# A change to a kernel

A Trainium2 kernel in Tile for eight cores. Each change is traced through the code before it is run; then its result is given, and at the end why.

## The inputs

From the reference program:

~~~python
D_MODEL = 1024
BATCH = 1
SEQ = 1024
DEPTH = 1
CHUNK = 64
Q_BLOCK = 2 * CHUNK
D_MIX = D_MODEL
ATTN_HEADS = 8
HEAD_DIM = 64
D_ATTN = ATTN_HEADS * HEAD_DIM
D_CONV = D_MIX - D_ATTN
CONV_WIDTH = 3
N_EXPERTS = 32
TOP_K = 4
D_EXPERT = D_MODEL
SWIGLU_LIMIT = 7.0
SWIGLU_ALPHA = 1.702
MOE_BLOCK = 128
N_MOD = 6
EPS = 1e-6
SPLITS = (D_ATTN, 2 * D_ATTN, 3 * D_ATTN, 3 * D_ATTN + ATTN_HEADS,
          3 * D_ATTN + ATTN_HEADS + D_CONV, 3 * D_ATTN + ATTN_HEADS + 2 * D_CONV)
D_IN_PROJ = 3 * D_ATTN + ATTN_HEADS + 3 * D_CONV
kernel_name = "hybrid_fox_shortconv_moe_adaln"
_drawn_inputs = setup_float32
def setup_float32(seed: int = 0) -> dict:
    key = jax.random.key(0)
    ks = jax.random.split(key, 20)
    L, D = DEPTH, D_MODEL
    nrm = jax.random.normal
    return {
        "x": nrm(ks[0], (BATCH, SEQ, D), jnp.float32),
        "c": nrm(ks[1], (BATCH, D), jnp.float32),
        "w_ada": nrm(ks[2], (L, D, N_MOD * D), jnp.float32) * (0.5 * D ** -0.5),
        "b_ada": nrm(ks[3], (L, N_MOD * D), jnp.float32) * 0.01,
        "norm1_w": 1.0 + 0.1 * nrm(ks[4], (L, D), jnp.float32),
        "w_in": nrm(ks[5], (L, D, D_IN_PROJ), jnp.float32) * D ** -0.5,
        "b_forget": 3.0 + 0.5 * nrm(ks[6], (L, ATTN_HEADS), jnp.float32),
        "q_norm_w": 1.0 + 0.1 * nrm(ks[7], (L, HEAD_DIM), jnp.float32),
        "k_norm_w": 1.0 + 0.1 * nrm(ks[8], (L, HEAD_DIM), jnp.float32),
        "conv_w": nrm(ks[9], (L, CONV_WIDTH, D_CONV), jnp.float32) * CONV_WIDTH ** -0.5,
        "attn_out_norm_w": 1.0 + 0.1 * nrm(ks[10], (L, D_ATTN), jnp.float32),
        "conv_out_norm_w": 1.0 + 0.1 * nrm(ks[11], (L, D_CONV), jnp.float32),
        "w_out": nrm(ks[12], (L, D_MIX, D), jnp.float32) * D_MIX ** -0.5,
        "norm2_w": 1.0 + 0.1 * nrm(ks[13], (L, D), jnp.float32),
        "w_router": nrm(ks[14], (L, D, N_EXPERTS), jnp.float32) * D ** -0.5,
        "b_router": nrm(ks[15], (L, N_EXPERTS), jnp.float32) * 0.01,
        "w_gate_up": nrm(ks[16], (L, N_EXPERTS, D, 2 * D_EXPERT), jnp.float32) * D ** -0.5,
        "b_gate_up": nrm(ks[17], (L, N_EXPERTS, 2 * D_EXPERT), jnp.float32) * 0.01,
        "w_down": nrm(ks[18], (L, N_EXPERTS, D_EXPERT, D), jnp.float32) * D_EXPERT ** -0.5,
        "b_down": nrm(ks[19], (L, N_EXPERTS, D), jnp.float32) * 0.01,
    }
def setup_float32(seed=0):
    import zlib
    import numpy as np
    out = dict(_drawn_inputs(seed))
    spreads = {}
    factors = {'b_ada': 3.027,
     'q_norm_w': 3.563,
     'k_norm_w': 3.945,
     'b_router': 6.101,
     'b_gate_up': 29.273,
     'b_down': 35.677}
    for name, (base, spread) in spreads.items():
        noise = np.random.default_rng([zlib.crc32(name.encode()), seed]).standard_normal(out[name].shape)
        drawn = base * np.exp(spread * noise) if base else spread * noise
        out[name] = __import__('jax').numpy.asarray(drawn.astype(out[name].dtype))
    for name, factor in factors.items():
        out[name] = (out[name] * factor).astype(out[name].dtype)
    return out
def setup_inputs():
    return {k: jnp.asarray(v).astype(jnp.bfloat16) for k, v in setup_float32(0).items()}
~~~

## The kernel

This version passes the check below. Parts that the changes do not touch are left out, as marked.

~~~python
from contextlib import ExitStack
import concourse.bass as bass
from concourse import dve_ops, mybir
from concourse.kernels.custom_comms.mesh import tile_mesh_allgather_device
from concourse.replica_groups import get_cc_xor_peer_info
BF = mybir.dt.bfloat16
F32 = mybir.dt.float32
I32 = mybir.dt.int32
ACTF = mybir.ActivationFunctionType
OP = mybir.AluOpType
AX = mybir.AxisListType
ET = mybir.EngineType
RG = [list(range(8))]
EPS = 1e-6
M8 = ("core_a", "core_b", "hbm")
NBK = 3
CH = 128 * NBK
NJ = 3
NB9 = NBK * NJ
def input_shard_spec():
    return {
        "w_ada": (None, None, M8),
        "b_ada": (None, M8),
        "b_forget": (None, M8),
        "conv_w": (None, None, M8),
        "w_gate_up": (None, M8, None, None),
        "b_gate_up": (None, M8, None),
        "w_down": (None, M8, None, None),
        "b_down": (None, M8, None),
    }
def kernel(tc, ins, outs):
    nc = tc.nc
    V, S, G, T = nc.vector, nc.scalar, nc.gpsimd, nc.tensor
# ... lines 34 to 36 left out
    def dep(a, b):
        tc.add_manual_dep(
            a.ins, b.ins.name,
            mybir.DependencyInfo(mybir.DependencyClass.Sync, mybir.DependencyReason.DATA),
            reason="throttle",
        )
    with es:
        es.enter_context(tc.manual_schedule())
        cp = es.enter_context(tc.sbuf_pool(name="const", bufs=1))
        wp = es.enter_context(tc.sbuf_pool(name="wts", bufs=1))
        pp = es.enter_context(tc.psum_pool(name="ps", bufs=1))
        dp = es.enter_context(tc.tile_pool(name="dr", bufs=1, space=bass.MemoryType.DRAM))
        def ps(name, shape=(128, 512), dt=F32, bufs=8):
            return pp.tile(list(shape), dt, name=name, tag="ps", bufs=bufs)
        hg = dp.tile([1024, 1024], BF, name="hg")
        acc = [dp.tile([1024 + CH, 512], BF, name=f"acc{c}") for c in range(2)]
        pW = tc.sbuf_pool(name="pW", bufs=1, side="right")
        pw = pW.__enter__()
        wout = pw.tile([128, 8, 1024], BF, name="wout")
        pO = tc.sbuf_pool(name="pO", bufs=1)
        po_ = pO.__enter__()
        xT = po_.tile([128, 8, 1024], BF, name="xT")
        wpj = po_.tile([128, 8, 392], BF, name="wpj")
        wps = po_.tile([128, 8, 392], BF, name="wps")
        pA = tc.sbuf_pool(name="pA", bufs=1)
        pa = pA.__enter__()
        wada = pa.tile([128, 8, 768], BF, name="wada")
        xt = []
        def xload(t):
            xt.append(pa.tile([128, 1024], BF, name=f"x{t}", tag="xt", bufs=5))
            nc.sync.dma_start(out=xt[t][:], in_=x[0, t * 128:(t + 1) * 128, :])
        c8 = cp.tile([8, 128], BF, name="c8")
        vA = cp.tile([14, 128], BF, name="vA")
        vB = cp.tile([16, 128], BF, name="vB")
        vC = cp.tile([96, 128], BF, name="vC")
        vD = cp.tile([2, 64], BF, name="vD")
        def rows(dst, src, eng=nc.scalar):
            return eng.dma_start(out=dst, in_=src.rearrange("o (k p) -> (o k) p", p=128))
        rows(c8[:], ins["c"][:, :])
# ... lines 76 to 87 left out
        def win_load(c0, off):
            nc.sync.dma_start(out=wpj[:, :, c0:c0 + 64], in_=win[:, :, bass.ds(pid * 64 + off, 64)])
# ... lines 90 to 93 left out
        ident = cp.tile([128, 128], BF, name="ident")
        G.memset(ident[:], 1.0)
        G.affine_select(out=ident[:], in_=ident[:], pattern=[[-1, 128]], compare_op=OP.is_equal, fill=0.0, base=0, channel_multiplier=1)
        ones = cp.tile([128, 128], BF, name="ones")
        V.memset(ones[:], 1.0)
        ones32 = cp.tile([128, 128], F32, name="ones32")
        V.memset(ones32[:], 1.0)
        u_inc = cp.tile([128, 128], F32, name="u_inc")
        G.memset(u_inc[:], 1.0)
        G.affine_select(out=u_inc[:], in_=u_inc[:], pattern=[[1, 128]], compare_op=OP.is_ge, fill=0.0, base=0, channel_multiplier=-1)
        mask_qk = cp.tile([128, 128], BF, name="mask_qk")
        G.memset(mask_qk[:], 0.0)
        G.affine_select(out=mask_qk[:], in_=mask_qk[:], pattern=[[-1, 128]], compare_op=OP.is_ge, fill=-30000.0, base=0, channel_multiplier=1)
        mask_kq = cp.tile([128, 128], BF, name="mask_kq")
        G.memset(mask_kq[:], 0.0)
        G.affine_select(out=mask_kq[:], in_=mask_kq[:], pattern=[[1, 128]], compare_op=OP.is_ge, fill=-30000.0, base=0, channel_multiplier=-1)
        def shift(base, name):
            m = cp.tile([128, 128], BF, name=name)
            G.memset(m[:], 1.0)
            G.affine_select(out=m[:], in_=m[:], pattern=[[-1, 128]], compare_op=OP.is_equal, fill=0.0, base=base, channel_multiplier=1)
            return m
# ... lines 115 to 118 left out
        u_str = cp.tile([128, 128], BF, name="u_str")
        V.tensor_tensor(u_str[:], u_inc[:], ident[:], OP.subtract)
        iota_q = cp.tile([128, 128], BF, name="iota_q")
        G.iota(iota_q[:], [[1, 128]], base=0, channel_multiplier=0, allow_small_or_imprecise_dtypes=True)
        iota_p = cp.tile([128, 1], F32, name="iota_p")
        G.iota(iota_p[:], [[0, 1]], base=0, channel_multiplier=1, allow_small_or_imprecise_dtypes=True)
        iota_9 = cp.tile([128, NB9], BF, name="iota_9")
        G.iota(iota_9[:], [[1, NB9]], base=0, channel_multiplier=0, allow_small_or_imprecise_dtypes=True)
        iota_r = cp.tile([128, 24], BF, name="iota_r")
        G.iota(iota_r[:], [[0, 3], [128, 8]], base=0, channel_multiplier=0, allow_small_or_imprecise_dtypes=True)
        segm = cp.tile([128, 4, 8], F32, name="segm")
        V.memset(segm[:], 1.0)
        V.memset(segm[:, :, 0:1], 0.0)
        v4 = cp.tile([128, 8], F32, name="v4")
        V.memset(v4[:], 3e38)
        qkw = cp.tile([66, 1], F32, name="qkw")
        V.memset(qkw[:], 1.0)
        dump = cp.tile([128, NB9], F32, name="dump")
# ... lines 137 to 139 left out
        def rsqrt_pair(d0, s0, d1, s1, scale):
            va = cp.tile([128, 2], F32, name="nv_p")
            aa = cp.tile([128, 2], F32, name="na_p")
# ... lines 143 to 152 left out
        def rsqrt(dst, src, n, scale):
            nt_n[0] += 1
            i = nt_n[0]
            v = cp.tile([128, n], F32, name=f"nv_{i}")
            a = cp.tile([128, n], F32, name=f"na_{i}")
# ... lines 158 to 166 left out
        def cols(src, n, m, name):
            p = ps("pvec", (128, 128), BF)
            T.transpose(p[0:m, 0:n], src, ident[0:n, 0:n])
            d = cp.tile([m, n], F32, name=name)
            V.tensor_copy(out=d[:], in_=p[0:m, 0:n])
            return d
        cpz = ps("pc", (128, 8), BF)
        T.transpose(cpz[:], c8[:], ident[0:8, 0:8])
        sil = cp.tile([128, 8], BF, name="sil")
        ce = cp.tile([128, 8], F32, name="ce")
# ... lines 177 to 186 left out
        modsh = cp.tile([128, 6], F32, name="modsh")
        V.tensor_tensor(modsh[:], mps[:], vtA[:, 8:14], OP.add)
        moda = cp.tile([128, 8, 6], F32, name="moda")
# ... lines 190 to 192 left out
        a1 = cp.tile([128, 8], F32, name="a1")
        a2 = cp.tile([128, 8], F32, name="a2")
        v16 = cp.tile([128, 56], BF, name="v16")
        ss = cp.tile([128, 8], F32, name="ss")
        rs = cp.tile([128, 8], F32, name="rs")
        def xstep(t):
            onv = t in (3, 6)
            junk = pa.tile([128, 1024], BF, name="junk", tag=f"junk{onv}", bufs=1)
# ... lines 201 to 214 left out
        V.tensor_copy(out=v16[:, 0:48], in_=mod)
        V.tensor_copy(out=v16[:, 48:56], in_=a2[:])
        for c0, off in ((193, 1544), (257, 2056), (321, 2568)):
            win_load(c0, off)
        bf_b = cp.tile([128, 1], BF, name="bf_b")
        cwb = cp.tile([128, 3, 64], BF, name="cwb")
        xown = pw.tile([128, 1024], BF, name="xown")
        brow = cp.tile([1, 32], BF, name="brow")
        wr = cp.tile([128, 8, 32], BF, name="wr")
# ... lines 224 to 230 left out
        def pf(dst, src):
            d = nc.sync.dma_start(out=dst, in_=src)
            if len(hist) >= depth[0]:
                dep(d, hist[-depth[0]])
            hist.append(d)
            if small:
                a, b = small.pop(0)
                nc.sync.dma_start(out=a, in_=b)
        def gsrc(e, k):
            return ins["w_gate_up"][0, e, k * 128:(k + 1) * 128, :]
        def dsrc(e, k):
            return ins["w_down"][0, e, k * 128:(k + 1) * 128, :]
        wgu, wdn = {}, {}
        def load_expert(e, wgu_only=False, wdn_only=False):
            if not wdn_only:
                g_ = wp.tile([128, 8, 2048], BF, name=f"wgu{e}", tag="wgu", bufs=2)
                wgu[e] = [g_[:, k, :] for k in range(8)]
                load_slabs(e, range(8), ())
            if not wgu_only:
                d_ = wp.tile([128, 8, 1024], BF, name=f"wdn{e}", tag="wdn", bufs=2)
                wdn[e] = [d_[:, k, :] for k in range(8)]
                load_slabs(e, (), range(2) if e == 1 else range(8))
        def load_slabs(e, gk, dk):
            for h in range(2):
                for k in gk:
                    hs = slice(h * 512, (h + 1) * 512)
                    pf(wgu[e][k].rearrange("p (g f) -> p g f", g=2)[:, :, hs], gsrc(e, k).rearrange("p (g f) -> p g f", g=2)[:, :, hs])
            for k in dk:
                pf(wdn[e][k][:, :], dsrc(e, k))
# ... lines 260 to 263 left out
        zt = pw.tile([128, 1024], BF, name="zt")
# ... lines 265 to 272 left out
        def bcast_mm(c0):
            out_ = []
            for h in range(2):
                p = ps("pb", (128, 4, 128))
                for k in range(4):
                    c = c0 + 4 * h + k
                    T.matmul(p[:, k, :], lhsT=v16[:, c:c + 1].broadcast_to([128, 128]), rhs=ident[:], start=True, stop=True, skip_group_check=True)
                out_.append(p)
            return out_
        def bcast(c0, o, eng):
            for h, p in enumerate(bcast_mm(c0)):
                eng(o[:, h * 512:(h + 1) * 512], p[:].rearrange("p a b -> p (a b)"))
        def vcopy(o, i):
            V.tensor_copy(out=o, in_=i)
        g1b = pw.tile([128, 1024], BF, name="g1b")
        a2b = pw.tile([128, 1024], BF, name="a2b")
        sh2b = pw.tile([128, 1024], BF, name="sh2b")
        def scale_w(c0, c1):
            for k in range(8):
                if k % 2:
                    S.activation(wps[:, k, c0:c1], wpj[:, k, c0:c1], ACTF.Copy, scale=a1[:, k:k + 1])
                else:
                    V.tensor_scalar(wps[:, k, c0:c1], wpj[:, k, c0:c1], a1[:, k:k + 1], None, OP.mult)
        bias = po_.tile([128, 385], F32, name="bias")
        def bias_mm(c0, c1):
            p = ps("pbias")
            for k in range(8):
                T.matmul(p[:, 0:c1 - c0], lhsT=v16[:, k:k + 1].broadcast_to([128, 128]), rhs=wpj[:, k, c0:c1], start=(k == 0), stop=(k == 7))
            S.copy(bias[:, c0:c1], p[:, 0:c1 - c0])
        qkv = po_.tile([128, 8, 193], F32, name="qkv")
        sq = po_.tile([128, 8, 128], BF, name="sq")
        ssq = cp.tile([128, 8, 2], F32, name="ssq")
        dmy = cp.tile([128, 1], F32, name="dmy")
        hp = [slice(2 * i, 2 * i + 2) for i in range(4)]
        def proj(hh):
            pv = ps("pv", (128, 2, 256))
            for t in range(2):
                tt = 2 * hh + t
                for k in range(8):
                    T.matmul(pv[:, t, 0:193], lhsT=xT[:, k, tt * 128:(tt + 1) * 128], rhs=wps[:, k, 0:193], start=(k == 0), stop=(k == 7), skip_group_check=True)
            return pv
        def proj_evac(hh, pv):
            for t in range(2):
                tt = 2 * hh + t
                V.scalar_tensor_tensor(qkv[:, tt, :], pv[:, t, 0:193], rs[:, tt:tt + 1], bias[:, 0:193], OP.mult, OP.add)
            S.activation(sq[:, hp[hh], :], qkv[:, hp[hh], 0:128], ACTF.Square)
        def sq_sum(hh):
            V.tensor_reduce(ssq[:, hp[hh], :].rearrange("p a b -> p (a b)"), sq[:, hp[hh], :].rearrange("p a (g d) -> p (a g) d", d=64), AX.X, OP.add)
# ... lines 321 to 342 left out
        pA.__exit__(None, None, None)
        pB = tc.sbuf_pool(name="pB", bufs=1)
        pb = pB.__enter__()
        zf = cp.tile([128, 8], F32, name="zf")
        lf = cp.tile([128, 8], F32, name="lf")
        bf32 = cp.tile([128, 1], F32, name="bf32")
        V.tensor_copy(out=bf32[:], in_=bf_b[:])
        V.tensor_scalar(zf[:], qkv[:, :, 192], bf32[:], -1.0, OP.add, OP.mult)
        S.activation(lf[:], zf[:], ACTF.Softplus)
        sq_sum(3)
        rq = cp.tile([128, 8, 2], F32, name="rq")
        rsqrt(rq[:].rearrange("p a b -> p (a b)"), ssq[:].rearrange("p a b -> p (a b)"), 16, 1.0 / 64)
        qtok = pb.tile([128, 8, 68], BF, name="qtok")
        ktok = pb.tile([128, 8, 68], BF, name="ktok")
        vaug = pb.tile([128, 8, 65], BF, name="vaug")
# ... lines 358 to 360 left out
        G.tensor_copy(out=vaug[:, :, 0:64], in_=qkv[:, :, 128:192])
# ... lines 362 to 364 left out
        lfp = cp.tile([128, 8], F32, name="lfp")
# ... lines 366 to 368 left out
        ncum = cp.tile([128, 8], F32, name="ncum")
        kaug = pb.tile([68, 1024], BF, name="kaug")
        qaug = pb.tile([68, 1024], BF, name="qaug")
        cv = pb.tile([128, 8, 192], BF, name="cv")
        def conv_proj(hh):
            pv = ps("pc2", (128, 2, 256))
            for t in range(2):
                tt = 2 * hh + t
                for k in range(8):
                    T.matmul(pv[:, t, 0:192], lhsT=xT[:, k, tt * 128:(tt + 1) * 128], rhs=wps[:, k, 193:385], start=(k == 0), stop=(k == 7), skip_group_check=True)
            for t in range(2):
                tt = 2 * hh + t
                S.activation(cv[:, tt, :], pv[:, t, 0:192], ACTF.Copy, scale=rs[:, tt:tt + 1])
        conv_proj(0)
        conv_proj(1)
        conv_proj(2)
        conv_proj(3)
        S.activation(dmy[:], lf[:, 0:1], ACTF.Exp)
        pq = ps("pq", (128, 8, 128), BF)
        for t in range(8):
            T.transpose(pq[0:66, t, :], qtok[:, t, 0:66], ident[:])
        pcum = ps("pcum", (128, 8))
        T.matmul(pcum[:], lhsT=u_inc[:], rhs=lf[:], start=True, stop=False)
        T.matmul(pcum[:], lhsT=ones32[:], rhs=lfp[:], start=False, stop=True)
        V.tensor_copy(out=ncum[:], in_=pcum[:])
        V.tensor_copy(out=ktok[:, :, 64], in_=ncum[:])
        V.tensor_tensor(ktok[:, :, 65], ncum[:], ktok[:, :, 64], OP.subtract)
        pqf = pq[0:66].rearrange("p a b -> p (a b)")
        V.tensor_scalar(qaug[0:66, 0:512], pqf[:, 0:512], qkw[:], None, OP.mult)
        S.activation(qaug[0:66, 512:1024], pqf[:, 512:1024], ACTF.Copy, scale=qkw[:])
        pk = ps("pk", (128, 8, 128), BF)
        pkf = pk[0:68].rearrange("p a b -> p (a b)")
        for t in range(8):
            T.transpose(pk[0:68, t, :], ktok[:, t, :], ident[:])
        S.copy(kaug[:, 512:1024], pkf[:, 512:1024])
        V.tensor_copy(out=kaug[:, 0:512], in_=pkf[:, 0:512])
        zc = pb.tile([128, 8, 64], BF, name="zc")
        zw = [pb.tile([128, 8, 64], BF, name=f"zw{j}") for j in range(3)]
        def conv_elem():
            G.tensor_tensor(cv[:, :, 64:192], cv[:, :, 64:192], bias[:, 257:385].unsqueeze(1).broadcast_to([128, 8, 128]), OP.add)
            G.tensor_tensor(zc[:], cv[:, :, 64:128], cv[:, :, 128:192], OP.mult)
            for j in range(3):
                G.tensor_tensor(zw[j][:], zc[:], cwb[:, j:j + 1, :].broadcast_to([128, 8, 64]), OP.mult)
            G.tensor_tensor(cv[:, :, 0:64], cv[:, :, 0:64], bias[:, 193:257].unsqueeze(1).broadcast_to([128, 8, 64]), OP.add)
        wr2 = cp.tile([128, 8, 32], BF, name="wr2")
        rbias = cp.tile([128, 32], F32, name="rbias")
        bu1 = cp.tile([128, 64], F32, name="bu1")
        def router_bias():
            prb = ps("prb", (128, 32))
            for k in range(8):
                T.matmul(prb[:], lhsT=v16[:, 24 + k:25 + k].broadcast_to([128, 128]), rhs=wr[:, k, :], start=(k == 0), stop=False)
            T.matmul(prb[:], lhsT=ones[0:1, :], rhs=brow[:], start=False, stop=True)
            S.copy(rbias[:], prb[:])
            G.tensor_tensor(wr2[:], wr[:], a2[:].unsqueeze(2).broadcast_to([128, 8, 32]), OP.mult)
        def wout_scale(eng, kr):
            for k in kr:
                eng.tensor_tensor(wout[:, k, :], wout[:, k, :], g1b[:], OP.mult)
        def warm(n, w=512):
            pw_ = ps("pwarm")
            for _ in range(n):
                T.matmul(pw_[:, 0:w], lhsT=ones[:], rhs=g1b[:, 0:w], start=True, stop=True)
        m2 = cp.tile([128, 4, 2], F32, name="m2")
        mx = cp.tile([128, 8], F32, name="mx")
        ptA = pb.tile([128, 2688], BF, name="ptA")
        pt = [ptA[:, 0:1024], ptA[:, 1024:1920], ptA[:, 1920:2688]] + [pb.tile([128, 1024 - 128 * j], BF, name=f"pt{j}")[:] for j in range(3, 8)]
        send = pb.tile([128, 8, 64], BF, name="send")
        sendc = pb.tile([128, 8, 64], BF, name="sendc")
        rec = pw.tile([128, 8, 64], BF, name="rec")
        recc = pw.tile([128, 8, 64], BF, name="recc")
        def pass1(i):
            for c in range(i // 4 + 1):
                w = min(512, (i + 1) * 128 - c * 512)
                diag = (i // 4) == c
                p = ps("ps1")
                T.matmul(p[:, 0:w], lhsT=qaug[0:66, i * 128:(i + 1) * 128], rhs=kaug[0:66, c * 512:c * 512 + w], start=True, stop=not diag, skip_group_check=True)
                if diag:
                    T.matmul(p[:, w - 128:w], lhsT=ident[:], rhs=mask_qk[:], start=False, stop=True, skip_group_check=True)
                V.tensor_reduce(mx[:, i:i + 1] if i < 4 else m2[:, i - 4, c:c + 1], p[:, 0:w], AX.X, OP.max)
        def mkdiag(c):
            hs = slice(4 * c, 4 * c + 4)
            if c:
                V.tensor_reduce(mx[:, hs], m2[:], AX.X, OP.max)
            V.tensor_scalar(qtok[:, hs, 66], mx[:, hs], -1.0, None, OP.mult)
            V.scalar_tensor_tensor(qtok[:, hs, 67], mx[:, hs], -1.0, qtok[:, hs, 66], OP.mult, OP.subtract)
            p = ps("pmt", (128, 4, 128), BF)
            for t in range(4):
                T.transpose(p[0:4, t, :], qtok[:, 4 * c + t, 64:68], ident[:])
            V.tensor_copy(out=qaug[64:68, c * 512:(c + 1) * 512], in_=p[0:4].rearrange("p a b -> p (a b)"))
        def pass2(c):
            for j in range(8):
                q0 = max(j * 128, c * 512)
                q1 = (c + 1) * 512
                if q0 >= q1:
# ... lines 462 to 464 left out
                diag = q0 == j * 128
                T.matmul(p[:, 0:w], lhsT=kaug[:, j * 128:(j + 1) * 128], rhs=qaug[:, q0:q1], start=True, stop=not diag, skip_group_check=True)
                if diag:
                    T.matmul(p[:, 0:128], lhsT=ident[:], rhs=mask_kq[:], start=False, stop=True, skip_group_check=True)
                S.activation(pt[j][:, q0 - 128 * j:q1 - 128 * j], p[:, 0:w], ACTF.Exp)
        def pvmm(c):
            po = ps("po", (128, 4, 128))
            for t in range(4):
                i = 4 * c + t
                for j in range(i + 1):
                    T.matmul(po[:, t, 0:65], lhsT=pt[j][:, (i - j) * 128:(i - j + 1) * 128], rhs=vaug[:, j, :], start=(j == 0), stop=(j == i), skip_group_check=True)
            return po
        def pv_out(c, po):
            rl = cp.tile([128, 4], F32, name="rl", tag="rl", bufs=2)
            V.reciprocal(rl[:], po[:, :, 64])
            V.tensor_tensor(send[:, 4 * c:4 * c + 4, :], po[:, :, 0:64], rl[:].unsqueeze(2).broadcast_to([128, 4, 64]), OP.mult)
        wout_scale(G, (4, 5, 6))
        with tc.collective(replica_groups=RG, shared_outs=[rec[:], recc[:]], sems=2) as cc:
            def a2a(q, dst, src):
                inc = cc.remote_dma_broadcast_einops(dst[:], src[:], remote_sem=cc.sems[q], rearrange="R P S F -> S P R F")
                cc.wait_inc(cc.sems[q], inc, acquire=[dst[:]])
# ... lines 486 to 500 left out
            py = ps("py", (128, 8, 64))
            T.matmul(py[:], lhsT=ident[:], rhs=zw[2][:], start=True, stop=False, skip_group_check=True)
            T.matmul(py[:], lhsT=sh1m[:], rhs=zw[1][:], start=False, stop=False, skip_group_check=True)
            T.matmul(py[:], lhsT=sh2m[:], rhs=zw[0][:], start=False, stop=False, skip_group_check=True)
            T.matmul(py[:, 1:8, :], lhsT=xs1m[:], rhs=zw[1][:, 0:7, :], start=False, stop=False, skip_group_check=True)
            T.matmul(py[:, 1:8, :], lhsT=xs2m[:], rhs=zw[0][:, 0:7, :], start=False, stop=True, skip_group_check=True)
            V.tensor_tensor(sendc[:], py[:], cv[:, :, 0:64], OP.mult)
            a2a(0, recc, sendc)
# ... lines 509 to 516 left out
        g2s = cp.tile([128, 8], F32, name="g2s")
        bdg = cp.tile([128, 32], F32, name="bdg")
        V.tensor_scalar(g2s[:], v16[:, 40:48], 1.0 / 1.702, None, OP.mult)
        for e in range(4):
            V.tensor_tensor(bdg[:, 8 * e:8 * e + 8], vtC[:, 64 + 8 * e:72 + 8 * e], v16[:, 40:48], OP.mult)
        bcast(48, a2b, S.copy)
        pB.__exit__(None, None, None)
        pO.__exit__(None, None, None)
        pL3 = es.enter_context(tc.sbuf_pool(name="pL3", bufs=1, reuse_waits="tile"))
        wgu[2] = [pL3.tile([128, 2048], BF, name=f"wgu2_{k}")[:] for k in range(8)]
        pP = tc.sbuf_pool(name="post", bufs=1)
        pp_ = pP.__enter__()
        x1 = pp_.tile([128, 1024], F32, name="x1")
        s3 = cp.tile([128, 2], F32, name="s3")
        x1b = cp.tile([128, 1024], BF, name="x1b")
        j2 = pp_.tile([128, 8, 64], BF, name="j2")
        j3 = pp_.tile([128, 1024], BF, name="j3")
        mxT = pp_.tile([128, 8, 128], BF, name="mxT")
        h2T = pp_.tile([128, 8, 128], BF, name="h2T")
        r2 = [cp.tile([128, 1], F32, name=f"r2{a}") for a in range(2)]
        ss2 = [cp.tile([128, 1], F32, name=f"ss2{a}") for a in range(2)]
        pbl = bcast_mm(24)
        def turn_in(src):
            pmx = ps("pmx", (128, 4, 128), BF)
            for b in range(4):
                T.transpose(pmx[:, b, :], src[:].rearrange("p a b -> p (a b)")[:, 128 * b:128 * b + 128], ident[:])
            return pmx
        def project(a, h):
            p = ps(f"pw{a}{h}")
            for k in range(4):
                T.matmul(p[:], lhsT=mxT[:, 4 * a + k, :], rhs=wout[:, 4 * a + k, h * 512:(h + 1) * 512], start=(k == 0), stop=(k == 3))
            return p
        wrec = cp.tile([128, 8, 16], F32, name="wrec")
        cB = tc.collective(replica_groups=RG, shared_outs=[wrec[:], hg[:]], sems=2)
        cc = cB.__enter__()
        h2 = pp_.tile([128, 1024], BF, name="h2")
        h2f = [pp_.tile([128, 512], F32, name=f"h2f{h}") for h in range(2)]
        pm1 = turn_in(recc)
        warm(9)
        S.activation(j2[:], recc[:], ACTF.Square, accum_out=ss2[1][:])
        pm0 = turn_in(rec)
        S.activation(j2[:], rec[:], ACTF.Square, accum_out=ss2[0][:])
        for i, p in enumerate(pbl):
            S.copy(sh2b[:, i * 512:(i + 1) * 512], p[:].rearrange("p a b -> p (a b)"))
# ... lines 561 to 567 left out
        for h in range(2):
            hs = slice(h * 512, (h + 1) * 512)
            pwc, pwa = pws[h]
            V.scalar_tensor_tensor(x1[:, hs], pwc[:], r2[1][:], xown[:, hs], OP.mult, OP.add)
            V.scalar_tensor_tensor(x1b[:, hs], pwa[:], r2[0][:], x1[:, hs], OP.mult, OP.add)
            S.activation(j3[:, hs], x1b[:, hs], ACTF.Square, accum_out=s3[:, h:h + 1])
            G.tensor_tensor(h2f[h][:], x1b[:, hs], a2b[:, hs], OP.mult)
            p = ps("ph", (128, 4, 128), BF)
            for k in range(4):
                T.transpose(p[:, k, :], x1b[:, (4 * h + k) * 128:(4 * h + k + 1) * 128], ident[:])
            ph.append(p)
        V.tensor_copy(out=h2T[:, 0:4, :], in_=ph[0][:])
        S.copy(h2T[:, 4:8, :], ph[1][:])
        s3s = cp.tile([128, 1], F32, name="s3s")
        V.tensor_tensor(s3s[:], s3[:, 0:1], s3[:, 1:2], OP.add)
        r3 = cp.tile([128, 1], F32, name="r3")
# ... lines 584 to 587 left out
        lg = cp.tile([128, 32], F32, name="lg")
        V.scalar_tensor_tensor(lg[:], plg[:], r3[:], rbias[:], OP.mult, OP.add)
        v8 = cp.tile([128, 8], F32, name="v8")
        V.max(v8[:], lg[:])
        V.tensor_copy(out=v4[:, 0:4], in_=v8[:, 0:4])
        nv1 = cp.tile([128, 1], F32, name="nv1")
        V.tensor_scalar(nv1[:], v8[:, 0:1], -1.0, None, OP.mult)
        lgr = cp.tile([128, 32], F32, name="lgr")
        V.match_replace(lgr[:], v4[:], lg[:], 3e38)
        wsend = cp.tile([128, 8, 16], F32, name="wsend")
        msk = cp.tile([128, 32], BF, name="msk")
        S.activation(h2f[1][:], h2f[1][:], ACTF.Copy, scale=r3[:])
        G.tensor_tensor(h2[:, 512:1024], h2f[1][:], sh2b[:, 512:1024], OP.add)
        V.tensor_scalar(msk[:], lgr[:], 1e38, None, OP.is_ge)
        ex = cp.tile([128, 32], F32, name="ex")
        S.activation(ex[:], lg[:], ACTF.Exp, bias=nv1[:])
        S.activation(dmy[:], ex[:, 0:1], ACTF.Silu)
        ppl = ps("ppl", (128, 2, 32))
        T.matmul(ppl[:, 0, :], lhsT=u_str[:], rhs=msk[:], start=True, stop=True, skip_group_check=True)
        T.matmul(ppl[:, 1, :], lhsT=ones[:], rhs=msk[:], start=True, stop=True, skip_group_check=True)
        wsum = cp.tile([128, 1], F32, name="wsum")
        exm = cp.tile([128, 32], F32, name="exm")
        V.scalar_tensor_tensor(exm[:], ex[:], 1.0, msk[:], OP.mult, OP.mult, accum_out=wsum[:])
        V.tensor_copy(out=wsend[:, :, 4:8], in_=msk[:].rearrange("p (s e) -> p s e", e=4))
        V.reciprocal(wsum[:], wsum[:])
        V.tensor_copy(out=wsend[:, :, 8:12], in_=ppl[:, 0, :].rearrange("p (s e) -> p s e", e=4))
        V.tensor_copy(out=wsend[:, :, 12:16], in_=ppl[:, 1, :].rearrange("p (s e) -> p s e", e=4))
# ... lines 615 to 622 left out
        pW.__exit__(None, None, None)
        pL = es.enter_context(tc.sbuf_pool(name="pL", bufs=1, side="right", reuse_waits="tile"))
        mp = es.enter_context(tc.sbuf_pool(name="moe", bufs=1, reuse_waits="tile"))
        wdn[2] = [pL.tile([128, 1024], BF, name=f"wdn2_{k}")[:] for k in range(8)]
        tot = cp.tile([128, 4, 8], F32, name="tot")
        V.tensor_copy(out=tot[:], in_=wrec[:, :, 12:16].rearrange("p r e -> p e r"))
        inc = cp.tile([128, 4, 8], F32, name="inc")
        V.tensor_tensor_scan(inc[:].rearrange("p a b -> p (a b)"), segm[:].rearrange("p a b -> p (a b)"), tot[:].rearrange("p a b -> p (a b)"), 0.0, OP.mult, OP.add)
        pos = cp.tile([128, 4, 8], F32, name="pos")
        qf = cp.tile([128, 4, 8], BF, name="qf")
        bf = cp.tile([128, 4, 8], F32, name="bfk")
        bi = cp.tile([128, 4, 8], I32, name="bi")
        bfb = cp.tile([128, 4, 8], BF, name="bfb")
        whi = cp.tile([128, 4, 8], BF, name="whi")
        wlo = cp.tile([128, 4, 8], BF, name="wlo")
        wkv = wrec[:, :, 0:4].rearrange("p r e -> p e r")
        V.tensor_copy(out=whi[:], in_=wkv)
# ... lines 640 to 643 left out
        V.tensor_copy(out=bf[:], in_=bi[:])
# ... lines 645 to 647 left out
        cnt = cp.tile([128, 5 + 4 * NJ], F32, name="cnt")
        cnti = cp.tile([128, 5 + 4 * NJ], I32, name="cnti")
        def counts():
            V.tensor_copy(out=cnt[:, 0:4], in_=inc[:, :, 7])
            for j in range(NJ):
                V.tensor_scalar(cnt[:, 4 + 4 * j:8 + 4 * j], cnt[:, 0:4], -float(CH * j), 1.0, OP.add, OP.max)
            V.tensor_reduce(cnt[:, 4 + 4 * NJ:], cnt[:, 0:4], AX.X, OP.max)
            V.tensor_scalar(cnt[:, 4:4 + 4 * NJ], cnt[:, 4:4 + 4 * NJ], float(CH), None, OP.min)
            V.tensor_copy(out=cnti[:], in_=cnt[:])
        gidx, sidx, roww = {}, {}, {}
        def tables(es_, between=None):
            n, e0 = len(es_), es_[0]
            ohs = []
            vals = mp.tile([128, n * 8, 5, NB9], BF, name="vals", tag=f"vals{n}", bufs=1)
            ev = slice(e0, e0 + n)
            def flat(t):
                return t[:, ev, :].rearrange("p a b -> p (a b)").unsqueeze(2).broadcast_to([128, n * 8, NB9])
            asel = vals[:, :, 4, :]
            V.tensor_tensor(asel, iota_9[:].unsqueeze(1).broadcast_to([128, n * 8, NB9]), flat(bfb), OP.is_equal)
            for e in es_:
                oh = mp.tile([128, 8, 128], BF, name="oh", tag="yr" if n == 1 else "oh", bufs=3)
                V.tensor_tensor(oh[:], iota_q[:].unsqueeze(1).broadcast_to([128, 8, 128]), qf[:, e, :].unsqueeze(2).broadcast_to([128, 8, 128]), OP.is_equal)
                ohs.append(oh)
            V.tensor_scalar(vals[:, :, 0, :], asel, iota_p[:], None, OP.mult)
            V.tensor_tensor(vals[:, :, 1, :], asel, iota_r[:, 0:n * 8].unsqueeze(2).broadcast_to([128, n * 8, NB9]), OP.mult)
            for v, srcv in ((2, whi), (3, wlo)):
                V.tensor_tensor(vals[:, :, v, :], asel, flat(srcv), OP.mult)
            if between:
                between()
            pidx = ps("pidx", (128, n, 5 * NB9))
            for q in range(n):
                for r in range(8):
                    T.matmul(pidx[:, q, :], lhsT=ohs[q][:, r, :], rhs=vals[:, 8 * q + r, :, :].rearrange("p a b -> p (a b)"), start=(r == 0), stop=(r == 7), skip_group_check=True)
            return pidx
        def tables_out(es_, pidx, sfx=""):
            n = len(es_)
            tb = mp.tile([128, n, 5, NB9], F32, name="tb", tag=f"tb{n}", bufs=1)
            V.tensor_copy(out=tb[:].rearrange("p a b c -> p a (b c)"), in_=pidx[:])
            tok = cp.tile([128, n, NB9], F32, name=f"tok{es_[0]}{sfx}")
            V.tensor_tensor(tok[:], tb[:, :, 0, :], tb[:, :, 1, :], OP.add)
            sf = cp.tile([128, n, NB9], F32, name=f"sf{es_[0]}{sfx}")
            V.tensor_scalar(sf[:], tb[:, :, 4, :], -1.0, 1.0, OP.mult, OP.add)
            gi = cp.tile([128, n, NB9], I32, name=f"gidx{es_[0]}{sfx}")
            V.tensor_copy(out=gi[:], in_=tok[:])
            rw = cp.tile([128, n, NB9], F32, name=f"roww{es_[0]}{sfx}")
            V.tensor_tensor(rw[:], tb[:, :, 2, :], tb[:, :, 3, :], OP.add)
            V.tensor_tensor(sf[:], sf[:], dump[:].unsqueeze(1).broadcast_to([128, n, NB9]), OP.mult)
            si = cp.tile([128, n, NB9], I32, name=f"sidx{es_[0]}{sfx}")
            V.tensor_tensor(si[:], sf[:], tok[:], OP.add)
            for q, e in enumerate(es_):
                gidx[e], sidx[e], roww[e] = gi[:, q, :], si[:, q, :], rw[:, q, :]
        XTb = [mp.tile([128, 8, CH], BF, name="XT")] * 2
        act = mp.tile([128, 8, CH], BF, name="act")
        yT = mp.tile([128, 8, CH], BF, name="yT")
        sb = [mp.tile([128, CH], BF, name=f"sb{i}") for i in range(3)]
        ub = [mp.tile([128, CH], BF, name=f"ub{i}") for i in range(3)]
        bc1024 = nc.gpsimd.to_reg(1023)
        bcacc = nc.gpsimd.to_reg(1023 + CH)
        gins = {}
        def gather(e, j):
            xgs = []
            for b in range(NBK):
                i = NBK * j + b
                xg = mp.tile([128, 1024], BF, name="xg", tag="xg" if j == 0 else "yr", bufs=3)
                gins[b] = G.indirect_dma_start(out=xg[:], out_offset=None, in_=hg[:], in_offset=bass.IndirectOffsetOnAxis(ap=gidx[e][:, i:i + 1], axis=0), bounds_check=bc1024, oob_is_err=False)
                xgs.append(xg)
            return xgs
        def spread(e, xgs, br, act_only=False):
            XT = XTb[e % 2]
            for b in br:
                p = ps("pxg", (128, 8, 128), BF)
                for k in range(8):
                    T.transpose(p[:, k, :], xgs[b][:, k * 128:(k + 1) * 128], ident[:])
                if b == 1 and not act_only:
                    V.tensor_copy(out=XT[:, :, b * 128:(b + 1) * 128], in_=p[:])
                elif b == 2 and act_only:
                    S.copy(XT[:, 0:4, b * 128:(b + 1) * 128], p[:, 0:4, :])
                    V.tensor_copy(out=XT[:, 4:8, b * 128:(b + 1) * 128], in_=p[:, 4:8, :])
                else:
                    S.copy(XT[:, :, b * 128:(b + 1) * 128], p[:])
        def regs(e, j):
            shp = []
            for eng, E in ((T, ET.PE), (S, ET.Activation), (V, ET.DVE)):
                ci = 4 + 4 * j + e
                v = nc.values_load(cnti[0:1, ci:ci + 1], engines=[E], min_val=1, max_val=CH, skip_runtime_bounds_check_because="the counts are clamped to 1..CH before they are stored")
                r = eng.shape_register(4 * j + e)
                eng.move_shape([r], [[(1, v)]])
                shp.append(r)
            return shp
        def gateup(e, shp, hr):
            rp, ra, rv = shp
            XT = XTb[e % 2]
            for h in hr:
                pg_ = ps("pgate")
                pu_ = ps("pup")
                for k in range(8):
                    T.matmul(pg_[:, 0:CH].shape_from_register(rp), lhsT=wgu[e][k][:, h * 128:(h + 1) * 128], rhs=XT[:, k, :].shape_from_register(rp), start=(k == 0), stop=(k == 7))
                for k in range(8):
                    T.matmul(pu_[:, 0:CH].shape_from_register(rp), lhsT=wgu[e][k][:, 1024 + h * 128:1024 + (h + 1) * 128], rhs=XT[:, k, :].shape_from_register(rp), start=(k == 0), stop=(k == 7))
                s_ = sb[h % 3]
                u_ = ub[h % 3]
                gc = 16 * e + h
                V.tensor_scalar(s_[:].shape_from_register(rv), pg_[:, 0:CH].shape_from_register(rv), vtC[:, gc:gc + 1], 7.0, OP.add, OP.min)
                S.activation(s_[:].shape_from_register(ra), s_[:].shape_from_register(ra), ACTF.Silu, scale=1.702)
                V.tensor_scalar(u_[:].shape_from_register(rv), pu_[:, 0:CH].shape_from_register(rv), bu1[:, gc + 8:gc + 9], -6.0, OP.add, OP.max)
                V.tensor_scalar(u_[:].shape_from_register(rv), u_[:].shape_from_register(rv), 8.0, None, OP.min)
                if h:
                    glu(h - 1, rv)
            glu(hr[-1], rv)
        def glu(h, rv):
            V.custom_op(dve_ops.TENSOR_MUL_SAT, out=act[:, h, :].shape_from_register(rv), in0=ub[h % 3][:].shape_from_register(rv), in1=sb[h % 3][:].shape_from_register(rv), s0=3e38, s1=-3e38)
        def down(e, shp, dr):
            rp, ra, rv = shp
            for d in dr:
                p = ps("pdn")
                for h in range(8):
                    T.matmul(p[:, 0:CH].shape_from_register(rp), lhsT=wdn[e][h][:, d * 128:(d + 1) * 128], rhs=act[:, h, :].shape_from_register(rp), start=(h == 0), stop=(h == 7))
                bd = 8 * e + d
                S.activation(yT[:, d, :].shape_from_register(ra), p[:, 0:CH].shape_from_register(ra), ACTF.Identity, bias=bdg[:, bd:bd + 1], scale=g2s[:, d:d + 1])
        def warm_x(n):
            pw_ = ps("pwarm")
            for _ in range(n):
                T.matmul(pw_[:], lhsT=ident[:], rhs=x1b[:, 0:512], start=True, stop=True)
        last = {0: [], 1: []}
        tick = cp.tile([1, 1], F32, name="tick")
        def scatter(e, j, cr, rows=None):
            now = {c: [] for c in cr}
            n = 4 * len(cr)
            pt = [None] * NBK
            def turn(b, ds_):
                if pt[b] is None:
                    pt[b] = ps("pyt", (128, 8, 128), BF)
                for d in ds_:
                    T.transpose(pt[b][:, d, :], yT[:, 4 * cr[0] + d, b * 128:(b + 1) * 128], ident[:])
            if rows is not None:
                for b in range(NBK):
                    turn(b, range(n - 1))
            for b in range(NBK):
                i = NBK * j + b
                turn(b, range(n) if rows is None else (n - 1,))
                p = pt[b]
                yr = rows[:, b, :] if rows is not None else mp.tile([128, 1024], BF, name="yr", tag="yr", bufs=3)
                pf_ = p[:].rearrange("p a b -> p (a b)")[:, 0:n * 128]
                if b == 1:
                    S.activation(yr[:, 0:n * 128], pf_, ACTF.Copy, scale=roww[e][:, i:i + 1])
                else:
                    V.tensor_scalar(yr[:, 0:n * 128], pf_, roww[e][:, i:i + 1], None, OP.mult)
                for q, c in enumerate(cr):
                    d_ = G.indirect_dma_start(out=acc[c][:], out_offset=bass.IndirectOffsetOnAxis(ap=sidx[e][:, i:i + 1], axis=0), in_=yr[:, q * 512:(q + 1) * 512], in_offset=None, bounds_check=bcacc, oob_is_err=True, compute_op=OP.add)
                    for o in last[c]:
                        dep(d_, o)
                    if j == 0:
                        for o in now[c]:
                            tc.declare_no_dep(d_.ins, o.ins, reason="the blocks of one expert hold different tokens, and empty slots have rows of their own")
                        now[c].append(d_)
                if len(cr) == 1:
                    m_ = G.memset(tick[:], 0.0)
            if j == 0:
                last.update(now)
        counts()
        shp = regs(0, 0)
        p0 = tables((0,))
        tables_out((0,), p0)
        def more(e, j):
            xo = gather(e, j)
            spread(e, xo, range(NBK))
            shj = regs(e, j)
            gateup(e, shj, range(8))
            down(e, shj, range(8))
            scatter(e, j, (0, 1))
        def refill(e):
            for k in range(8):
                G.dma_start(out=wgu[0][k], in_=gsrc(e, k))
                G.dma_start(out=wdn[0][k], in_=dsrc(e, k))
        own = dict(wgu), dict(wdn), dict(gidx), dict(sidx), dict(roww)
        eng5 = [ET.PE, ET.Activation, ET.DVE, ET.Pool]
        cmax = nc.values_load(cnti[0:1, 4 + 4 * NJ:5 + 4 * NJ], engines=eng5, min_val=0, max_val=1024, skip_runtime_bounds_check_because="a count of the 1024 tokens")
        with tc.If(cmax > CH):
            G.memset(yT[:], 0.0)
            for e in range(4):
                ctot = nc.values_load(cnti[0:1, e:e + 1], engines=eng5, min_val=0, max_val=1024, skip_runtime_bounds_check_because="a count of the 1024 tokens")
                with tc.If(ctot > CH):
                    if e:
                        refill(e)
                        wgu[e], wdn[e] = wgu[0], wdn[0]
                        tables_out((e,), tables((e,)), "o")
                    more(e, 1)
                    with tc.If(ctot > 2 * CH):
                        more(e, 2)
            refill(0)
        wgu, wdn, gidx, sidx, roww = own
        xgs = gather(0, 0)
        load_slabs(1, (), (2,))
        dep(hist[-1], gins[0])
        load_slabs(1, (), range(3, 8))
        load_slabs(2, range(8), range(8))
        G.memset(yT[:], 0.0)
        def first():
            spread(0, xgs, (0, 1, 2), True)
        p1 = tables((1, 2, 3), first)
        tables_out((1, 2, 3), p1)
        xgs = gather(1, 0)
        for e in range(3):
            gateup(e, shp, range(8))
            if e == 0:
                load_expert(3, wgu_only=True)
            spread(e + 1, xgs, (0, 1))
            down(e, shp, range(8))
            if e == 0:
                load_expert(3, wdn_only=True)
            spread(e + 1, xgs, (2,))
            shp = regs(e + 1, 0)
            if e < 2:
                xgs = gather(e + 2, 0)
            scatter(e, 0, (0, 1))
        pf4 = wp.tile([128, 16384], BF, name="pf4", tag="wgu", bufs=2)
        FP = [(256 * q, 256) for q in range(4)]
        part = [pf4[:, 8 * a:8 * (a + w)].rearrange("p (r f) -> p r f", f=w) for a, w in FP]
        fin = [pf4[:, 8192 + 8 * a:8192 + 8 * (a + w)].rearrange("p (r f) -> p r f", f=w) for a, w in FP]
        G.memset(pf4[:, 8192:], 0.0)
        ob = mp.tile([128, 1024], BF, name="ob", tag="xg", bufs=3)
        with tc.collective(replica_groups=RG, shared_outs=[pf4[:]], sems=8) as cc:
            def exchange(c, qs):
                m_ = G.memset(tick[:], 0.0)
                for o in last[c]:
                    dep(m_, o)
                for q in qs:
                    a, w = FP[q]
                    inc = cc.remote_dma_broadcast_einops(part[q], acc[c][0:1024, a % 512:a % 512 + w], remote_sem=cc.sems[q], rearrange="R (S p) f -> S p R f")
                    cc.wait_inc(cc.sems[q], inc, acquire=[part[q]])
            def total(q):
                a, w = FP[q]
                p = ps("pcmb")
                T.matmul(p[:, 0:w], lhsT=ident[:], rhs=x1b[:, a:a + w], start=True, stop=False)
                for r in range(8):
                    T.matmul(p[:, 0:w], lhsT=ident[:], rhs=part[q][:, r, :], start=False, stop=(r == 7))
                (vcopy, S.copy)[q % 2](ob[:, a:a + w], p[:, 0:w])
                (vcopy, S.copy)[1 - q % 2](fin[q][:, 0, :], p[:, 0:w])
            def to_first(send, recv):
                for arm in tc.SwitchCoreId([ET.Pool], n=128):
                    rank = arm.logical % 8
                    if rank:
                        a, w = FP[send]
                        to = get_cc_xor_peer_info(arm.logical, rank)
                        cc.remote_dma(fin[send][:, rank, :], ob[:, a:a + w], remote_sem=cc.sems[4 + send], pid=to.peer_pid, routing_id=to.peer_routing_id, dma_engine_mask=to.peer_dma_mask)
                    else:
                        inc = sum(bin(get_cc_xor_peer_info(arm.logical + r, r).peer_dma_mask).count("1") for r in range(1, 8))
                        for q in recv:
                            cc.wait_inc(cc.sems[4 + q], inc, acquire=[fin[q][:, 1:8, :]])
            def store(q):
                a, w = FP[q]
                with tc.If(pid == 0):
                    nc.sync.dma_start(out=out[0][:, a:a + w].rearrange("(r p) f -> p r f", p=128), in_=fin[q])
            gateup(3, shp, range(8))
            zz = wp.tile([128, 16384], BF, name="zz", tag="wgu", bufs=2)
            rows = [zz[:, 1536 * c:1536 * (c + 1)].rearrange("p (b f) -> p b f", f=512) for c in range(2)]
            down(3, shp, range(0, 5))
            scatter(3, 0, (0,), rows[0])
            exchange(0, (0, 1))
            down(3, shp, range(5, 8))
            scatter(3, 0, (1,), rows[1])
            exchange(1, (2, 3))
            warm_x(6)
            total(0)
            to_first(0, ())
            total(1)
            to_first(1, (0, 1))
            store(0)
            store(1)
            warm_x(4)
            total(2)
            to_first(2, (2,))
            store(2)
            total(3)
            to_first(3, (3,))
            store(3)
~~~

## The check

Each version is built for the chip and then run in the instruction-level simulator with its race detector on. The run must end, and the outputs must be finite and agree with the reference within bounds. A version can fail by a data race, a semaphore race, a deadlock, NaN or inf, wrong values, a read of memory that it has not written, or a refusal by the build. The simulator fills memory that was never written with NaN and refuses most reads of bytes that still belong to an earlier tile. Tile gives a tile its slot at its first write; tiles of one tag take their slots in the order in which the code first writes them, while other ready work may be reordered; a deadlock over slots is found when the kernel is built. The race detector takes semaphore waits and drains, with what follows from them, as order. Queue order serves between TensorE's matmuls and transposes, except in the row-tile case below; on another engine it does not order a compute instruction's write after an earlier compute instruction's read, whatever the distance. It also counts as data races, when nothing orders them, two engines on one PSUM bank and 32-partition quadrant, reads included; two matmuls from different row tiles of one tiling mode into one bank and quadrant; and two Pool instructions in which different Q7 cores both read or both write the same 16 partitions, the cores being counted from each operand's start partition. A wait on an engine's compute instruction covers its earlier compute instructions. Most reads of SBUF or PSUM bytes last written under another tensor's name are refused, padding included.

## Change 1, to the kernel above

~~~diff
--- before.py
+++ after.py
@@ -770,23 +770,15 @@
                 T.matmul(pw_[:], lhsT=ident[:], rhs=x1b[:, 0:512], start=True, stop=True)
         last = {0: [], 1: []}
         tick = cp.tile([1, 1], F32, name="tick")
-        def scatter(e, j, cr, rows=None):
+        def scatter(e, j, cr):
             now = {c: [] for c in cr}
             n = 4 * len(cr)
-            pt = [None] * NBK
-            def turn(b, ds_):
-                if pt[b] is None:
-                    pt[b] = ps("pyt", (128, 8, 128), BF)
-                for d in ds_:
-                    T.transpose(pt[b][:, d, :], yT[:, 4 * cr[0] + d, b * 128:(b + 1) * 128], ident[:])
-            if rows is not None:
-                for b in range(NBK):
-                    turn(b, range(n - 1))
             for b in range(NBK):
                 i = NBK * j + b
-                turn(b, range(n) if rows is None else (n - 1,))
-                p = pt[b]
-                yr = rows[:, b, :] if rows is not None else mp.tile([128, 1024], BF, name="yr", tag="yr", bufs=3)
+                p = ps("pyt", (128, 8, 128), BF)
+                for d in range(n):
+                    T.transpose(p[:, d, :], yT[:, 4 * cr[0] + d, b * 128:(b + 1) * 128], ident[:])
+                yr = mp.tile([128, 1024], BF, name="yr", tag="yr", bufs=3)
                 pf_ = p[:].rearrange("p a b -> p (a b)")[:, 0:n * 128]
                 if b == 1:
                     S.activation(yr[:, 0:n * 128], pf_, ACTF.Copy, scale=roww[e][:, i:i + 1])
@@ -800,8 +792,6 @@
                         for o in now[c]:
                             tc.declare_no_dep(d_.ins, o.ins, reason="the blocks of one expert hold different tokens, and empty slots have rows of their own")
                         now[c].append(d_)
-                if len(cr) == 1:
-                    m_ = G.memset(tick[:], 0.0)
             if j == 0:
                 last.update(now)
         counts()
@@ -841,11 +831,19 @@
         dep(hist[-1], gins[0])
         load_slabs(1, (), range(3, 8))
         load_slabs(2, range(8), range(8))
+        for b in range(1, NBK):
+            G.memset(act[:, :, b * 128:b * 128 + 1], 0.0)
         G.memset(yT[:], 0.0)
         def first():
             spread(0, xgs, (0, 1, 2), True)
         p1 = tables((1, 2, 3), first)
         tables_out((1, 2, 3), p1)
+        cb = cp.tile([128, NBK], F32, name="cb")
+        cbi = cp.tile([128, NBK], I32, name="cbi")
+        for b in range(NBK):
+            V.tensor_scalar(cb[:, b:b + 1], cnt[:, 3:4], -128.0 * b, 1.0, OP.add, OP.max)
+        V.tensor_scalar(cb[:], cb[:], 128.0, None, OP.min)
+        V.tensor_copy(out=cbi[:], in_=cb[:])
         xgs = gather(1, 0)
         for e in range(3):
             gateup(e, shp, range(8))
@@ -898,14 +896,61 @@
                 a, w = FP[q]
                 with tc.If(pid == 0):
                     nc.sync.dma_start(out=out[0][:, a:a + w].rearrange("(r p) f -> p r f", p=128), in_=fin[q])
+            bsh = []
+            for b in range(NBK):
+                for eng, E in ((T, ET.PE), (S, ET.Activation)):
+                    v = nc.values_load(cbi[0:1, b:b + 1], engines=[E], min_val=1, max_val=128, skip_runtime_bounds_check_because="the counts are clamped to 1..128 before they are stored")
+                    r = eng.shape_register(4 * NJ + b)
+                    eng.move_shape([r], [[(1, v)]])
+                    bsh.append(r)
             gateup(3, shp, range(8))
             zz = wp.tile([128, 16384], BF, name="zz", tag="wgu", bufs=2)
-            rows = [zz[:, 1536 * c:1536 * (c + 1)].rearrange("p (b f) -> p b f", f=512) for c in range(2)]
-            down(3, shp, range(0, 5))
-            scatter(3, 0, (0,), rows[0])
-            exchange(0, (0, 1))
-            down(3, shp, range(5, 8))
-            scatter(3, 0, (1,), rows[1])
+            rows = [zz[:, 512 * NBK * c:512 * NBK * (c + 1)].rearrange("p (b f) -> p b f", f=512) for c in range(2)]
+            pys, pds, now = {}, {}, {0: [], 1: []}
+            def turn(c, b, ds_):
+                if (c, b) not in pys:
+                    pys[c, b] = ps("pyt", (128, 4, 128), BF)
+                for d in ds_:
+                    T.transpose(pys[c, b][:, d - 4 * c, :], yT[:, d, b * 128:(b + 1) * 128], ident[:])
+            def drop(c, b):
+                V.tensor_scalar(rows[c][:, b, :], pys[c, b][:].rearrange("p a b -> p (a b)"), roww[3][:, b:b + 1], None, OP.mult)
+                d_ = G.indirect_dma_start(out=acc[c][:], out_offset=bass.IndirectOffsetOnAxis(ap=sidx[3][:, b:b + 1], axis=0), in_=rows[c][:, b, :], in_offset=None, bounds_check=bcacc, oob_is_err=True, compute_op=OP.add)
+                for o in last[c]:
+                    dep(d_, o)
+                for o in now[c]:
+                    tc.declare_no_dep(d_.ins, o.ins, reason="the blocks of one expert hold different tokens, and empty slots have rows of their own")
+                now[c].append(d_)
+                G.memset(tick[:], 0.0)
+            def down_block(b, ds_):
+                rp, ra = bsh[2 * b:2 * b + 2]
+                bs = slice(b * 128, (b + 1) * 128)
+                if b not in pds:
+                    pds[b] = ps("pdn", (128, 4, 128))
+                for d in ds_:
+                    p = pds[b][:, d - 4, :]
+                    for h in range(8):
+                        T.matmul(p.shape_from_register(rp), lhsT=wdn[3][h][:, d * 128:(d + 1) * 128], rhs=act[:, h, bs].shape_from_register(rp), start=(h == 0), stop=(h == 7), skip_group_check=True)
+                    S.activation(yT[:, d, bs].shape_from_register(ra), p.shape_from_register(ra), ACTF.Identity, bias=bdg[:, 24 + d:25 + d], scale=g2s[:, d:d + 1])
+            down(3, shp, range(0, 4))
+            for b in range(NBK):
+                turn(0, b, (0, 1, 2))
+            down_block(0, (4,))
+            for b in range(NBK):
+                turn(0, b, (3,))
+                drop(0, b)
+            down_block(0, (5, 6, 7))
+            for b in range(1, NBK):
+                down_block(b, (4,))
+                turn(1, b - 1, (4, 5, 6, 7))
+                drop(1, b - 1)
+                if b == 1:
+                    last[0] = now[0]
+                    exchange(0, (0, 1))
+                down_block(b, (5, 6, 7))
+            turn(1, NBK - 1, (4, 5, 6))
+            turn(1, NBK - 1, (7,))
+            drop(1, NBK - 1)
+            last[1] = now[1]
             exchange(1, (2, 3))
             warm_x(6)
             total(0)
~~~

### Trace

1. Hunks in order.
- `scatter` loses `rows`, `turn` and the `len(cr) == 1` memset of `tick`. It keeps tags "ps" and "yr".
- `act` columns 128 and 256 get Pool memsets.
- `cb` (F32, [128,3]) and `cbi` (I32) are new in `cp`, computed from `cnt[:, 3:4]`.
- Shape registers `4 * NJ + b` = 12, 13, 14 are loaded on PE and Activation.
- The expert 3 tail is rewritten. `down` covers d 0..3 and `down_block` covers d 4..7 per 128-column block, with PSUM tiles `pds[b]` and `pys[c,b]`, rows in `zz`, `drop`, and `exchange(0)` moved between drops.

2. `scatter` without `rows`. The remaining calls are `scatter(e, 0, (0, 1))` for e = 0..2 and `scatter(e, j, (0, 1))` in `more`, all with n = 8. The old path with `rows is None` did `turn(b, range(n))` on a fresh bank, and the new loop does the same transposes. The `tick` memset was skipped at `len(cr) == 2`, so these calls lose no instruction. `last.update(now)` still leaves three descriptors per half from expert 2.

3. Counts. For b = 0, 1, 2 `cb` is max(n3 - 128b, 1), then min 128. With n3 = 150 this gives 128, 22, 1. With n3 = 128 it gives 128, 1, 1. With n3 = 500 it gives 128, 128, 128, and the tokens past 384 belong to `more`. The values are whole and small, so the conversion into `cbi` is exact. `cnt[:, 3]` is expert 3's total, copied from `inc[:, :, 7]`; the in-place clamps in `counts` touch only columns 4 and up. All three columns of `cb` are written before the `min`.

4. Shape registers. `regs` uses `4 * j + e`, at most 8 + 3 = 11, so 12..14 collide with none. `bsh` is appended T then S, so `bsh[2 * b:2 * b + 2]` is (PE, Activation) of block b. Each engine loads its own register from a written `cbi`. `values_load` uses the same form as `cnti`, with v between 1 and 128. The Trainium skill does not say how many shape registers an engine has; this is a residual risk without a printed line against it.

5. Could a matmul read unwritten `act`? `glu` writes columns 0..min(n,384)-1 per expert. Block b reads `act[:, h, bs]` for `cb` columns. Where n3 > 128b, those columns were written by expert 3's `gateup`. Otherwise exactly one column, 128 or 256, is read, and `G.memset(act[:, :, b * 128:b * 128 + 1], 0.0)` wrote it for all 8 h. An earlier expert may have overwritten it with finite numbers. Column 0 is always written, since the count is at least 1. The memset precedes `gateup(0)` in code, so Tile orders the Vector writes after it. Both Pool memsets start at partition 0, so each Q7 core has the same 16 partitions in both.

6. What do the transposes read from `yT`? They read all 128 columns of a block while the shaped activations write only `cb` of them. `G.memset(yT[:], 0.0)` made every byte finite, and later experts leave finite values. An empty slot has `roww` 0 and a dump row through `sidx`, so stale columns add nothing to a token. For live columns, d 0..3 come from `down(3, shp, range(0, 4))` and d 4..7 from the three block passes. The bias index 24 + d equals 8 * 3 + d, and `g2s[:, d:d + 1]` is unchanged.

7. Order of the tail. The first trips put d 0..2 of blocks 0, 1, 2 into `pys[0,0..2]`, then `down_block(0, (4,))`, then d 3 with `drop(0, b)`, then d 5..7 of block 0. At b = 1: d 4 of block 1, `turn(1, 0, (4, 5, 6, 7))` after all of block 0 is written, `drop(1, 0)`, `exchange(0)`, then d 5..7 of block 1. At b = 2: d 4 of block 2, turn and drop of (1,1), then d 5..7 of block 2. Lastly `turn(1, 2, ...)` and `drop(1, 2)`. Every `yT` read follows its write in code, so a Tile dependency exists. Slot `d - 4 * c` runs 0..3 in each half, so all 512 columns exist before Vector reads.

8. Does `pds[b]` make a bank conflict? It is 4 x 128 x 4 = 2048 bytes, one bank. Activation reads slice d 4 while PE next writes slice d 5 of that bank in all quadrants. If unordered, that is a race by the check. Tile, however, tracks dependencies by bank: two engines on the same bank within one tensor are serialized, even at disjoint columns. PE therefore waits for the Activation read, and that read waits for its matmuls. A static extent suffices, because the bank is the same whatever the register holds.

9. Accumulation bits in that bank. The Trainium skill's PSUM page says a `first_mm` clears bits over the whole bank but leaves the data. Group d 4 ends with h = 7 before d 5 starts, and groups do not interleave inside one `pds[b]`. The transposes issued between d 4 and d 5 go to the banks of `pys`. Finished slices keep their data, so no partial sum is lost. In `pys` nothing accumulates, and 128 two-byte columns per transpose pair evenly into words.

10. Bank slots. Numbered from the first `pyt`, first writes are: pyt00 0, pyt01 1, pyt02 2, pds0 3, pds1 4, pyt10 5, pds2 6, pyt11 7, pyt12 8. The ninth takes a slot whose tile, `pys[0,0]`, ended with `drop(0, 0)`, long before in code and needing no later PE work. The earlier `pdn` tiles end at their own activations. No cycle over eight slots forms.

11. `zz` has tag "wgu" with two slots: wgu0, wgu1, wgu3, pf4, zz. It takes wgu3's slot, and its first write is `drop(0, 0)`, after `gateup(3, ...)`. `rows[c][:, b, :]` is 512 columns at 1536c + 512b, ending at 3072. Vector writes all 512 before the DMA reads them, so no padding is read. Vector takes one PSUM input, and `roww[3]` is an F32 pointer scalar in SBUF.

12. Scatters and exchange. `drop` keeps `dep(d_, o)` on `last[c]`, the no-dep only inside expert 3, and the `tick` memset. `last[0] = now[0]` is set at b = 1, when `now[0]` holds three DMAs, so `exchange(0, (0, 1))` makes its memset depend on all three. `last[1]` is set after the third c = 1 drop. Does `exchange(0)` touch bytes of later drops? It reads `acc[0]`, while the later drops add to `acc[1]`. Semaphores 0, 1, then 2, 3 are used once each. Every core issues `exchange(0)` without needing a peer's later drop, so a Pool wait there would close.

13. Space and build. `cb` and `cbi` add 24 bytes of data before padding; the total cannot be formed from printed lines. The strided operand `act[:, h, bs]` has a contiguous inner run of 128, and the shaped output has the same count v. Loading registers inside the collective is unusual beside `regs`, but the same context already holds `tc.If` and `SwitchCoreId`.

14. Weighing. No access was found unordered or unwritten. The riskiest new access is PE writing `pds[b]` slices beside Activation reads in one bank, closed by Tile's same-bank serialization. Next comes the single empty-block column of `act`, closed by the memset. What remains is an unseen builder limit on shape registers. The forecast is a pass.

Verdict before the run: it passes the check (chance of passing: 77 in 100).

### Result

The version passed the check.

## Why change 1 passed

A near version read memory that it had not written, or went out of bounds:

~~~text
concourse.bass_interp.WorkerFailure: Worker process crashed during simulation: 2 (exit code 1), 3 (exit code 1), 4 (exit code 1), 5 (exit code 1), 6 (exit code 1), 7 (exit code 1), 8 (exit code 1)
Worker 2 raised RuntimeError: Attempt to read data for sbuf tensor act_1248 (id: 181) accessed memory that's potentially conflicting with
- j3_1047 (line 533, id: 135)
(The other workers' errors are in this exception's `raised`, and on stderr.)
~~~

From that version to this one:

~~~diff
--- before.py
+++ after.py
@@ -832,4 +832,6 @@
         load_slabs(1, (), range(3, 8))
         load_slabs(2, range(8), range(8))
+        for b in range(1, NBK):
+            G.memset(act[:, :, b * 128:b * 128 + 1], 0.0)
         G.memset(yT[:], 0.0)
         def first():
~~~

The riskiest place is `down_block` for a block that holds none of expert 3's tokens. `cb` is clamped to at least 1, so PE still reads one column of `act[:, h, bs]`: column 128 or 256. `gateup` and `glu` write only as many columns as each expert's count, starting at 0. On a core where no expert that writes `act` reaches that column, nothing has stored there under the name `act`. `G.memset(act[:, :, b * 128:b * 128 + 1], 0.0)` for b = 1, 2 writes exactly that column for all eight h, before any `gateup` in the expert loop. Column 0 is always written because the count is at least 1.

The near version differs only by this loop. Its worker 2 was refused a read of `act` whose bytes still belonged to `j3`, an earlier tile in that space. The message names the tiles, not the instruction. The code reads `act` only in `down` and `down_block`, and `down` reads no more columns than `glu` wrote under the same count, so the reader is `down_block`'s matmul. The deciding rule, that most reads of bytes last written under another tensor's name are refused, a matmul's read of `act` here included, is the check's and the message's.

The other risk, PE writing one slice of `pds[b]` while Activation reads another in the same bank, is held by Tile's same-bank serialization.

On a chip. No chip run of this version is shown, and a pass in the simulator leaves that open.

The trace in hindsight. The forecast was right. Step 5 decided it: it asks whether an empty block's column is unwritten and closes on the memset, which the near version's failure confirms.

In step 10 the four `pdn` tiles of `down(3, shp, range(0, 4))` come before the nine listed; with eight slots the ninth listed does follow `pys[0,0]`, whose last reader, `drop(0, 0)`, is long before it in code.

The pass settles, for the simulator, step 4's doubt over registers 12 to 14 and step 13's over loading them inside the collective. Step 6's dump row and step 11's first two `wgu` tiles rest on left-out lines; the deciding step 5 does not.

To carry over. When a shaped read's count is clamped to at least one, check that the first column of every block, including an empty one, is written under that tensor's own name.
